# A change to a kernel

A Trainium2 kernel in Tile. Each change is traced through the code before it is run; then its result is given, and at the end why.

## The inputs

From the reference program:

~~~python
D_MODEL = 1024
BATCH = 1
SEQ = 1024
DEPTH = 1
D_MIX = D_MODEL
DIFF_WIDTH = D_MIX // 2
DIFF_HEADS = 4
DIFF_QK_DIM = 64
DIFF_V_DIM = DIFF_WIDTH // DIFF_HEADS
NSA_WIDTH = D_MIX - DIFF_WIDTH
NSA_HEADS = 8
NSA_HEAD_DIM = NSA_WIDTH // NSA_HEADS
NSA_KV_HEADS = 2
NSA_GROUP = NSA_HEADS // NSA_KV_HEADS
CMP_BLOCK = 32
CMP_STRIDE = 16
CMP_HIDDEN = 256
SEL_BLOCK = 64
SEL_TOPK = 8
N_LOCAL_BLOCKS = 2
FORCE_BONUS = 1000.0
WINDOW = 512
Q_BLOCK = 128
SEL_Q_BLOCK = 32
RMS_EPS = 1e-6
NEG_BIG = -1e30
COL_DIFF_Q = DIFF_HEADS * 2 * DIFF_QK_DIM
COL_DIFF_K = DIFF_HEADS * 2 * DIFF_QK_DIM
COL_DIFF_V = DIFF_WIDTH
COL_DIFF_Z = DIFF_WIDTH
COL_NSA_Q = NSA_WIDTH
COL_NSA_KV = 6 * NSA_KV_HEADS * NSA_HEAD_DIM
COL_NSA_Z = NSA_WIDTH
COL_NSA_GATE = 3 * NSA_HEADS
IN_COLS = COL_DIFF_Q + COL_DIFF_K + COL_DIFF_V + COL_DIFF_Z + COL_NSA_Q + COL_NSA_KV + COL_NSA_Z + COL_NSA_GATE
kernel_name = 'hymba_diffattn_nsa_block'
_drawn_inputs = setup_inputs
def setup_inputs(seed: int = 0) -> dict:
    key = jax.random.key(seed)
    ks = jax.random.split(key, 20)
    f32 = jnp.float32
    nrm = lambda k, shape, s: jax.random.normal(k, shape, f32) * s
    return {
        'x': nrm(ks[0], (BATCH, SEQ, D_MODEL), 1.0),
        'norm_g': 1.0 + nrm(ks[1], (DEPTH, D_MODEL), 0.02),
        'w_in': nrm(ks[2], (DEPTH, D_MODEL, IN_COLS), D_MODEL ** -0.5),
        'diff_q_norm_g': 1.0 + nrm(ks[3], (DEPTH, DIFF_QK_DIM), 0.02),
        'diff_k_norm_g': 1.0 + nrm(ks[4], (DEPTH, DIFF_QK_DIM), 0.02),
        'diff_lambda_q1': nrm(ks[5], (DEPTH, DIFF_QK_DIM), 0.1),
        'diff_lambda_k1': nrm(ks[6], (DEPTH, DIFF_QK_DIM), 0.1),
        'diff_lambda_q2': nrm(ks[7], (DEPTH, DIFF_QK_DIM), 0.1),
        'diff_lambda_k2': nrm(ks[8], (DEPTH, DIFF_QK_DIM), 0.1),
        'diff_subln_g': 1.0 + nrm(ks[9], (DEPTH, DIFF_V_DIM), 0.02),
        'nsa_q_norm_g': 1.0 + nrm(ks[10], (DEPTH, NSA_HEAD_DIM), 0.02),
        'nsa_k_norm_g': 1.0 + nrm(ks[11], (DEPTH, 3, NSA_HEAD_DIM), 0.02),
        'cmp_pos': nrm(ks[12], (DEPTH, 2, CMP_BLOCK, NSA_HEAD_DIM), 0.1),
        'cmp_w1': nrm(ks[13], (DEPTH, 2, CMP_BLOCK * NSA_HEAD_DIM, CMP_HIDDEN), (CMP_BLOCK * NSA_HEAD_DIM) ** -0.5),
        'cmp_b1': nrm(ks[14], (DEPTH, 2, CMP_HIDDEN), 0.01),
        'cmp_w2': nrm(ks[15], (DEPTH, 2, CMP_HIDDEN, NSA_HEAD_DIM), CMP_HIDDEN ** -0.5),
        'w_out': nrm(ks[16], (DEPTH, D_MIX, D_MODEL), D_MIX ** -0.5),
    }
def setup_inputs(seed=0):
    import zlib
    import numpy as np
    out = dict(_drawn_inputs(seed))
    spreads = {}
    factors = {'norm_g': 3.926,
     'diff_q_norm_g': 7.458,
     'diff_k_norm_g': 8.0,
     'diff_lambda_q1': 200.0,
     'diff_lambda_q2': 2.972,
     'diff_lambda_k2': 4.558,
     'diff_subln_g': 23.568,
     'nsa_q_norm_g': 8.0,
     'nsa_k_norm_g': 8.0,
     'cmp_pos': 5.695,
     'cmp_b1': 36.641}
    for name, (base, spread) in spreads.items():
        noise = np.random.default_rng([zlib.crc32(name.encode()), seed]).standard_normal(out[name].shape)
        drawn = base * np.exp(spread * noise) if base else spread * noise
        out[name] = __import__('jax').numpy.asarray(drawn.astype(out[name].dtype))
    for name, factor in factors.items():
        out[name] = (out[name] * factor).astype(out[name].dtype)
    return out
~~~

## The kernel

This version passes the check below.

~~~python
from contextlib import ExitStack
import concourse.bass as bass
import concourse.tile as tile
from concourse import mybir
from concourse.masks import make_identity
from concourse._compat import with_exitstack
F32 = mybir.dt.float32
F32R = mybir.dt.float32r
AF = mybir.ActivationFunctionType
ALU = mybir.AluOpType
AX = mybir.AxisListType
PSUM = bass.MemoryType.PSUM
DRAM = bass.MemoryType.DRAM
T = 1024
NT = 8
EPS = 1e-6
BIG = 1e30
LAM_INIT = 0.8 - 0.6
NSA_SLOPE = [2.0 ** -(h + 1) for h in range(8)]
DIFF_SLOPE = [2.0 ** -(2 * (h + 1)) for h in range(4)]
C_DQ, C_DK, C_DV, C_DZ, C_NQ, C_NKV, C_NZ, C_NG = 0, 512, 1024, 1536, 2048, 2560, 3328, 3840
@with_exitstack
def block_kernel(ctx: ExitStack, tc: tile.TileContext, x, norm_g, w_in, dq_g, dk_g, lq1, lk1, lq2, lk2,
                 sub_g, nq_g, nk_g, cmp_pos, cmp_w1, cmp_b1, cmp_w2, w_out, out):
    nc = tc.nc
    x = x[0]
    out = out[0]
    w_in = w_in[0]
    w_out = w_out[0]
    const = ctx.enter_context(tc.tile_pool(name="const", bufs=1))
    small = ctx.enter_context(tc.tile_pool(name="small", bufs=4))
    dram = ctx.enter_context(tc.tile_pool(name="dram", bufs=1, space=DRAM))
    psS = ctx.enter_context(tc.tile_pool(name="psS", bufs=2, space=PSUM))
    banks = {}
    def psum_split(stack, nt, na):
        banks["T"] = stack.enter_context(tc.tile_pool(name="psT", bufs=nt, space=PSUM))
        banks["A"] = stack.enter_context(tc.tile_pool(name="psA", bufs=na, space=PSUM))
    def bcast(src, n):
        return bass.AP(tensor=src.tensor, offset=src.offset, ap=[[0, 128], [1, n]])
    def column(src, off, n):
        return bass.AP(tensor=src.tensor, offset=src.offset + off, ap=[[1, n], [1, 1]])
    def S_tile():
        return psS.tile([128, 1024], F32, tag="S", name="S")
    def T_tile():
        return banks["T"].tile([128, 512], F32, tag="T", name="Tp")
    def A_tile():
        return banks["A"].tile([128, 512], F32, tag="A", name="A")
    ident = const.tile([128, 128], F32, name="ident")
    make_identity(nc, ident)
    neghalf = const.tile([128, 16], F32, name="neghalf")
    nc.gpsimd.memset(neghalf, -0.5)
    gains = const.tile([128, 6], F32, name="gains")
    G_NQ, G_KC, G_KS, G_KW, G_DQ, G_DK = (gains[:, i:i + 1] for i in range(6))
    nfac = const.tile([128, 8], F32, name="nfac")
    dfac = const.tile([128, 8], F32, name="dfac")
    for h in range(8):
        nc.gpsimd.memset(nfac[:, h:h + 1], 0.125 / NSA_SLOPE[h])
        nc.gpsimd.memset(dfac[:, h:h + 1], 0.125 / DIFF_SLOPE[h // 2])
    CM = const.tile([128, 120], F32, name="CM")
    nc.gpsimd.memset(CM, 0.0)
    nc.gpsimd.affine_select(CM, CM, pattern=[[-16, 120]], compare_op=ALU.is_ge, fill=-BIG, base=16 * 56 - 31,
                            channel_multiplier=1)
    rowok = const.tile([128, 1], F32, name="rowok")
    nc.gpsimd.memset(rowok, 1.0)
    nc.gpsimd.affine_select(rowok, rowok, pattern=[[0, 1]], compare_op=ALU.is_ge, fill=0.0, base=-31,
                            channel_multiplier=1)
    bonus = const.tile([128, 4, 16], F32, name="bonus")
    nc.gpsimd.memset(bonus, 0.0)
    for i in range(4):
        for half in range(2):
            b = bonus[64 * half:64 * half + 64, i]
            blk = 2 * (i + 4) + half
            if blk < 15:
                nc.gpsimd.memset(b[:, blk + 1:16], -1.0)
            nc.gpsimd.memset(b[:, blk - 1:blk + 1], 1000.0)
            nc.gpsimd.memset(b[:, 0:1], 1000.0)
    q_d = {n: dram.tile([NT, 64, 8, 128], F32, name=f"{n}_d") for n in ("nq", "dq")}
    kh_d = {n: dram.tile([nb, 128, T], F32R, name=f"{n}h_d") for n, nb in (("nk", 2), ("dk", 4))}
    kl_d = {n: dram.tile([nb, 128, T], F32R, name=f"{n}l_d") for n, nb in (("nk", 2), ("dk", 4))}
    kv_d = dram.tile([2, 128, T], F32, name="kv_d")
    v_d = dram.tile([128, 2, NT, 128], F32, name="v_d")
    dv_d = dram.tile([NT, 128, 512], F32, name="dv_d")
    dz_d = dram.tile([NT, 128, 512], F32, name="dz_d")
    nz_d = dram.tile([128, 4, T], F32, name="nz_d")
    xa_d = dram.tile([NT, 128, 1024], F32, name="xa_d")
    neglam = const.tile([128, 1], F32, name="neglam")
    sub_b = const.tile([128, 128], F32, name="sub_b")
    def load_consts(xp):
        nc.sync.dma_start(sub_b, bcast(sub_g, 128))
        for i, (src, off) in enumerate(((nq_g, 0), (nk_g, 0), (nk_g, 64), (nk_g, 128), (dq_g, 0), (dk_g, 0))):
            for j in range(2):
                nc.sync.dma_start(gains[64 * j:64 * j + 64, i:i + 1], column(src, off, 64))
        lamv = xp.tile([128, 4, 64], F32, name="lamv")
        for i, s in enumerate((lq1, lk1, lq2, lk2)):
            nc.sync.dma_start(lamv[:, i], bcast(s, 64))
        lprod = xp.tile([128, 2, 64], F32, name="lprod")
        nc.vector.tensor_tensor(lprod, lamv[:, 0:4:2], lamv[:, 1:4:2], op=ALU.mult)
        lsum = const.tile([128, 2], F32, name="lsum")
        nc.vector.tensor_reduce(lsum, lprod, axis=AX.X, op=ALU.add)
        nc.scalar.activation(lsum, lsum, AF.Exp)
        nc.vector.tensor_scalar(neglam, lsum[:, 1:2], lsum[:, 0:1], -LAM_INIT, op0=ALU.subtract, op1=ALU.add)
    kcK = const.tile([128, 128], F32R, name="kcK")
    vcbd = const.tile([128, 128], F32, name="vcbd")
    gates = const.tile([128, NT, 24], F32, name="gates")
    nc.vector.memset(vcbd, 0.0)
    def rms_heads(pool, ps, n, fac, dup=False):
        qn = pool.tile([128, 512], F32, tag="qn", name="qn", bufs=3)
        w = n * 64
        nc.scalar.activation(qn[:, :w], ps, AF.Square)
        ss = small.tile([128, 8], F32, tag="ss", name="ss")
        nc.vector.tensor_reduce(ss[:, :n], qn[:, :w].rearrange("p (n d) -> p n d", d=64), axis=AX.X, op=ALU.add)
        nc.vector.tensor_scalar(ss[:, :n], ss[:, :n], 1.0 / 64, EPS, op0=ALU.mult, op1=ALU.add)
        r = small.tile([128, 8], F32, tag="r", name="r")
        nc.gpsimd.tensor_tensor(r[:, :n], ss[:, :n], neghalf[:, :n], op=ALU.pow)
        if fac is not None:
            nc.vector.tensor_tensor(r[:, :n], r[:, :n], fac[:, :n], op=ALU.mult)
        if dup:
            nc.vector.tensor_tensor(qn[:, :2 * w].rearrange("p (n a d) -> p n a d", a=2, d=64),
                                    ps.rearrange("p (n o d) -> p n o d", d=64, o=1).to_broadcast([128, n, 2, 64]),
                                    r[:, :n, None, None].to_broadcast([128, n, 2, 64]), op=ALU.mult)
        else:
            nc.vector.tensor_tensor(qn[:, :w].rearrange("p (n d) -> p n d", d=64),
                                    ps.rearrange("p (n d) -> p n d", d=64),
                                    r[:, :n, None].to_broadcast([128, n, 64]), op=ALU.mult)
        return qn
    def transposed(src, nb):
        Tp = T_tile()
        for b in range(nb):
            nc.tensor.transpose(Tp[:, 128 * b:128 * b + 128], src[:, 128 * b:128 * b + 128], ident)
        return Tp[:, :nb * 128].rearrange("p (b t) -> p b t", t=128)
    def silu_into(pool, dst, z, n):
        e = pool.tile([128, 512], F32, tag="e", name="e", bufs=2)
        e = e[:, :n]
        nc.scalar.activation(e, z, AF.Exp, scale=-1.0)
        nc.vector.tensor_scalar_add(e, e, 1.0)
        nc.vector.reciprocal(e, e)
        nc.vector.tensor_tensor(dst, e, z, op=ALU.mult)
    with ExitStack() as p1:
        psum_split(p1, 2, 2)
        big = p1.enter_context(tc.tile_pool(name="p1big", bufs=1))
        wr = p1.enter_context(tc.tile_pool(name="p1r", bufs=4))
        wA = p1.enter_context(tc.tile_pool(name="p1a", bufs=1))
        ctxB, ctxS = ExitStack(), ExitStack()
        wB = ctxB.enter_context(tc.tile_pool(name="p1b", bufs=1, side="right"))
        st = ctxS.enter_context(tc.tile_pool(name="p1s", bufs=2))
        xh = big.tile([128, 8, T], F32R, name="xh")
        xl = big.tile([128, 8, T], F32R, name="xl")
        acc_n = [0]
        def acc_tile():
            acc_n[0] += 1
            return A_tile() if acc_n[0] % 2 else S_tile()[:, :512]
        def load_w(wk, c0, c1, extra=None, perm=False):
            n = c1 - c0
            hi = wk.tile([128, 8, 512], F32R, tag="whi", name="whi")
            lo = wk.tile([128, 8, 512], F32R, tag="wlo", name="wlo")
            for k in range(8):
                raw = wr.tile([128, 512], F32, tag="raw", name="raw")
                nc.sync.dma_start(raw[:, :n], w_in[128 * k:128 * k + 128, c0:c1])
                m = n
                if extra is not None:
                    m = n + extra[1] - extra[0]
                    nc.sync.dma_start(raw[:, n:m], w_in[128 * k:128 * k + 128, extra[0]:extra[1]])
                h_, l_, r_ = hi[:, k, :m], lo[:, k, :m], raw[:, :m]
                if perm:
                    h_ = h_.rearrange("p (g k d) -> p k g d", g=4, k=2)
                    l_ = l_.rearrange("p (g k d) -> p k g d", g=4, k=2)
                    r_ = r_.rearrange("p (k g d) -> p k g d", g=4, k=2)
                nc.scalar.activation(h_, r_, AF.Copy)
                nc.gpsimd.tensor_tensor(l_, r_, h_.bitcast(F32), op=ALU.subtract)
            return hi, lo
        def mm_tokens(hi, lo, tt, n):
            A = acc_tile()
            t0 = 128 * tt
            for k in range(8):
                a, b = xh[:, k, t0:t0 + 128], xl[:, k, t0:t0 + 128]
                nc.tensor.matmul(A[:, :n], a, hi[:, k, :n], start=(k == 0), stop=False)
                nc.tensor.matmul(A[:, :n], a, lo[:, k, :n], start=False, stop=False)
                nc.tensor.matmul(A[:, :n], b, hi[:, k, :n], start=False, stop=(k == 7))
            return A
        def k_pairs(kn, nb, g, name, b0, tt):
            K3 = transposed(kn, nb)
            kh = st.tile([128, 4, 128], F32R, tag="kh", name="kh")[:, :nb]
            kl = st.tile([128, 4, 128], F32R, tag="kl", name="kl")[:, :nb]
            nc.scalar.activation(kh, K3, AF.Copy, scale=g)
            nc.vector.scalar_tensor_tensor(kl, K3, g, kh.bitcast(F32), op0=ALU.mult, op1=ALU.subtract)
            for t, d in ((kh, kh_d), (kl, kl_d)):
                nc.sync.dma_start(d[name][b0:b0 + nb, :, 128 * tt:128 * tt + 128].rearrange("b p t -> p b t").bitcast(F32),
                                  t.bitcast(F32))
        def load_x(xp, tt):
            xt = xp.tile([128, T], F32, tag="xt", name="xt", bufs=3)
            nc.sync.dma_start(xt, x[128 * tt:128 * tt + 128])
            if tt == 0:
                nc.sync.dma_start(ng_b, bcast(norm_g, 1024))
            xs = xp.tile([128, T], F32, tag="xs", name="xs", bufs=1)
            ss = small.tile([128, 1], F32, tag="xss", name="xss")
            nc.scalar.activation(xs, xt, AF.Square, accum_out=ss)
            nc.vector.tensor_scalar(ss, ss, 1.0 / T, EPS, op0=ALU.mult, op1=ALU.add)
            r = small.tile([128, 1], F32, tag="xr", name="xr")
            nc.gpsimd.tensor_tensor(r, ss, neghalf[:, :1], op=ALU.pow)
            nc.vector.scalar_tensor_tensor(xt, xt, r, ng_b, op0=ALU.mult, op1=ALU.mult)
            t0 = 128 * tt
            for hf in range(2):
                X3 = transposed(xt[:, 512 * hf:512 * hf + 512], 4)
                k = slice(4 * hf, 4 * hf + 4)
                nc.scalar.activation(xh[:, k, t0:t0 + 128], X3, AF.Copy)
                nc.vector.tensor_tensor(xl[:, k, t0:t0 + 128], X3, xh[:, k, t0:t0 + 128].bitcast(F32), op=ALU.subtract)
        with ExitStack() as pc:
            xp = pc.enter_context(tc.tile_pool(name="xp", bufs=1))
            ng_b = xp.tile([128, 1024], F32, name="ng_b")
            load_x(xp, 0)
            load_x(xp, 1)
            w_c0 = load_w(wB, C_NKV, C_NKV + 384)
            for tt in range(NT):
                if tt + 2 < NT:
                    load_x(xp, tt + 2)
                if tt == 0:
                    load_consts(xp)
                t0 = 128 * tt
                if tt == 3:
                    w_c1 = load_w(wA, C_NKV + 384, C_NKV + 768, extra=(C_NG, C_NG + 24))
                A = mm_tokens(*w_c0, tt, 384)
                raw = st.tile([128, 512], F32, tag="qn", name="kvraw", bufs=3)
                nc.scalar.activation(raw[:, :256], A[:, :256], AF.Copy)
                kn = rms_heads(st, A[:, 256:384], 2, None)
                kvt = st.tile([128, 4, 128], F32, tag="z", name="kvt")[:, :2]
                nc.vector.tensor_copy(kvt, transposed(raw, 2))
                nc.sync.dma_start(kv_d[:, :, t0:t0 + 128].rearrange("b p t -> p b t"), kvt)
                k_pairs(kn, 1, G_KS, "nk", 0, tt)
        w_nq = load_w(wB, C_NQ, C_NQ + 512)
        for tt in range(NT):
            A = mm_tokens(*w_c1, tt, 408)
            v = st.tile([128, 2, 128], F32, tag="z", name="v")
            nc.scalar.activation(v[:, 0], A[:, 0:128], AF.Copy)
            nc.scalar.activation(v[:, 1], A[:, 256:384], AF.Copy)
            nc.sync.dma_start(v_d[:, :, tt], v)
            nc.scalar.activation(gates[:, tt], A[:, 384:408], AF.Exp, scale=-1.0)
            nc.vector.tensor_scalar_add(gates[:, tt], gates[:, tt], 1.0)
            nc.vector.reciprocal(gates[:, tt], gates[:, tt])
            kn = rms_heads(st, A[:, 128:256], 2, None)
            k_pairs(kn, 1, G_KW, "nk", 1, tt)
        def q_chunk(w, fac, g, dst, cmp_parts=False):
            for tt in range(NT):
                if cmp_parts:
                    if tt == 0:
                        flats = [cmp_flat(0), cmp_flat(1)]
                    if tt in (1, 4):
                        hT = cmp_hidden(tt // 4, flats[tt // 4])
                    if tt in (3, 6):
                        cmp_out(tt // 6, hT)
                qn = rms_heads(st, mm_tokens(*w, tt, 512), 8, fac)
                qT = st.tile([128, 4, 128], F32, tag="z", name="qT")
                nc.scalar.activation(qT, transposed(qn, 4), AF.Copy, scale=g)
                for a in range(2):
                    nc.sync.dma_start(dst[tt].rearrange("d (b a) t -> a d b t", a=2)[a], qT[64 * a:64 * a + 64])
        w_nz = load_w(wA, C_NZ, C_NZ + 512, perm=True)
        cctx = ExitStack()
        cp = cctx.enter_context(tc.tile_pool(name="cmp", bufs=1))
        pos_sb = cp.tile([128, 2, 16], F32, name="pos_sb")
        b1_sb = cp.tile([128, 2, 2], F32, name="b1_sb")
        w2_sb = cp.tile([128, 2, 2, 64], F32, name="w2_sb")
        with nc.allow_non_contiguous_dma(reason="small"):
            for i in range(2):
                nc.sync.dma_start(pos_sb[:, i], cmp_pos[0, i].rearrange("(a h) d -> (h d) a", h=2))
                nc.sync.dma_start(b1_sb[:, i], cmp_b1[0, i].rearrange("(a p) -> p a", p=128))
                nc.sync.dma_start(w2_sb[:, i], cmp_w2[0, i].rearrange("(a p) d -> p a d", p=128))
        def cmp_flat(i):
            flat = cp.tile([128, 16, 2, 64], F32, tag="flat", name="flat", bufs=2)
            nc.vector.memset(flat[:, :, :, 63:64], 0.0)
            for j in range(2):
                kvT = cp.tile([128, T], F32, tag="kvT", name="kvT")
                for half in range(2):
                    P = slice(64 * half, 64 * half + 64)
                    nc.sync.dma_start(kvT[P], kv_d[i, 64 * j:64 * j + 64])
                    base = kvT[P, half:half + 1]
                    src = bass.AP(tensor=base.tensor, offset=base.offset, ap=[list(base.ap[0]), [2, 16], [16, 63]])
                    nc.vector.tensor_tensor(flat[P, :, j, 0:63], src,
                                            pos_sb[P, i, :, None].to_broadcast([64, 16, 63]), op=ALU.add)
            return flat
        def cmp_hidden(i, flat):
            S = S_tile()
            for q2 in range(8):
                w1 = cp.tile([128, 2, 256], F32, tag="w1", name="w1", bufs=4)
                nc.sync.dma_start(w1, cmp_w1[0, i, 256 * q2:256 * q2 + 256].rearrange("(a p) n -> p a n", p=128))
                for a in range(2):
                    l2 = 2 * q2 + a
                    for nh in range(2):
                        nc.tensor.matmul(S[:, 512 * nh:512 * nh + 128], w1[:, a, 128 * nh:128 * nh + 128],
                                         flat[:, l2].rearrange("p k c -> p (k c)"), start=(l2 == 0), stop=(l2 == 15))
            z = cp.tile([128, 2, 128], F32, tag="cz", name="cz")
            for nh in range(2):
                nc.vector.tensor_scalar_add(z[:, nh], S[:, 512 * nh:512 * nh + 128], b1_sb[:, i, nh:nh + 1])
            hT = cp.tile([128, 2, 128], F32, tag="hT", name="hT")
            silu_into(st, hT.rearrange("p a c -> p (a c)"), z.rearrange("p a c -> p (a c)"), 256)
            return hT
        def cmp_out(i, hT):
            A = T_tile()
            for nh in range(2):
                nc.tensor.matmul(A[:, :64], hT[:, nh], w2_sb[:, i, nh], start=(nh == 0), stop=(nh == 1))
            if i == 0:
                kn = rms_heads(st, A[:, :64], 1, None, dup=True)
                K3 = transposed(kn, 1)[:, 0]
                nc.scalar.activation(kcK, K3, AF.Copy, scale=G_KC)
                nc.vector.scalar_tensor_tensor(kcK[64:128], K3[64:128], G_KC[64:128], kcK[64:128].bitcast(F32),
                                               op0=ALU.mult, op1=ALU.subtract)
            else:
                for j in range(2):
                    nc.vector.tensor_copy(vcbd[64 * j:64 * j + 64, 64 * j:64 * j + 64], A[64 * j:64 * j + 64, :64])
        q_chunk(w_nq, nfac, G_NQ, q_d["nq"], cmp_parts=True)
        cctx.close()
        hi, lo = w_nz
        w_dk = load_w(wB, C_DK, C_DK + 512)
        for th in range(2):
            for g in range(4):
                A = acc_tile()
                for k in range(8):
                    a, b = hi[:, k, 128 * g:128 * g + 128], lo[:, k, 128 * g:128 * g + 128]
                    m = slice(512 * th, 512 * th + 512)
                    nc.tensor.matmul(A, a, xh[:, k, m], start=(k == 0), stop=False)
                    nc.tensor.matmul(A, a, xl[:, k, m], start=False, stop=False)
                    nc.tensor.matmul(A, b, xh[:, k, m], start=False, stop=(k == 7))
                zt = st.tile([128, 512], F32, tag="z", name="zt")
                silu_into(st, zt, A, 512)
                nc.sync.dma_start(nz_d[:, g, 512 * th:512 * th + 512], zt)
        w_dq = load_w(wA, C_DQ, C_DQ + 512)
        for tt in range(NT):
            kn = rms_heads(st, mm_tokens(*w_dk, tt, 512), 8, None)
            k_pairs(kn, 4, G_DK, "dk", 0, tt)
        w_dz = load_w(wB, C_DZ, C_DZ + 512)
        q_chunk(w_dq, dfac, G_DQ, q_d["dq"])
        w_dv = load_w(wA, C_DV, C_DV + 512)
        for tt in range(NT):
            A = mm_tokens(*w_dz, tt, 512)
            zt = st.tile([128, 512], F32, tag="z", name="zt")
            silu_into(st, zt, A, 512)
            z3 = zt.rearrange("p (h d) -> p h d", h=4)
            nc.vector.tensor_tensor(z3, z3, sub_b[:, None, :].to_broadcast([128, 4, 128]), op=ALU.mult)
            nc.sync.dma_start(dz_d[tt], zt)
        ctxS.close()
        ctxB.close()
        sh = ctx.enter_context(tc.tile_pool(name="attn", bufs=2, side="right"))
        D = sh.tile([128, 1024], F32, name="D", bufs=1)
        nc.gpsimd.iota(D, pattern=[[1, 1024]], base=-896, channel_multiplier=-1, allow_small_or_imprecise_dtypes=True)
        nc.gpsimd.affine_select(D, D, pattern=[[-1, 1024]], compare_op=ALU.is_ge, fill=-BIG, base=896,
                                channel_multiplier=1)
        def q_stack(src):
            q = sh.tile([128, 8, 128], F32, tag="q", name="q", bufs=1)
            for a in range(2):
                nc.sync.dma_start(q[64 * a:64 * a + 64], src)
            QH = sh.tile([128, 8, 128], F32R, tag="QH", name="QH")
            QL = sh.tile([128, 8, 128], F32R, tag="QL", name="QL")
            nc.scalar.activation(QH, q, AF.Copy)
            nc.gpsimd.tensor_tensor(QL, q, QH.bitcast(F32), op=ALU.subtract)
            return QH, QL
        def k_load(dst, name, m, n=T):
            b, a = divmod(m, 2)
            for i, d in enumerate((kh_d, kl_d)):
                nc.sync.dma_start(dst[64 * i:64 * i + 64].bitcast(F32), d[name][b, 64 * a:64 * a + 64].bitcast(F32))
        def P_tile():
            return sh.tile([128, 1024], F32, tag="P", name="P", bufs=8)
        def softmax_head(QH, QL, h, K, bias, slope, n, ssum, P):
            S = S_tile()
            for c in range(0, n, 512):
                m = min(512, n - c)
                nc.tensor.matmul(S[:, c:c + m], QH[:, h], K[:, c:c + m], start=True, stop=False)
                nc.tensor.matmul(S[:, c:c + m], QL[:, h], K[:, c:c + m], start=False, stop=True)
            nm = small.tile([128, 1], F32, tag="nm", name="nm", bufs=8)
            nc.vector.tensor_tensor_reduce(out=P[:, :n], in0=S[:, :n], in1=bias, scale=-slope, scalar=3e38,
                                           op0=ALU.add, op1=ALU.min, accum_out=nm)
            nc.scalar.activation(P[:, :n], P[:, :n], AF.Exp, scale=-1.0, bias=nm, accum_out=ssum)
            return P
        def load_w_out(pool, raws, k0):
            woh = pool.tile([128, 4, 1024], F32R, name="woh")
            wol = pool.tile([128, 4, 1024], F32R, name="wol")
            for k in range(4):
                for nh in range(2):
                    c = slice(512 * nh, 512 * nh + 512)
                    raw = raws.tile([128, 512], F32, tag="wraw", name="wraw", bufs=2)
                    if k0 == 0:
                        nc.sync.dma_start(raw, w_out[128 * k:128 * k + 128, c])
                    else:
                        for j in range(2):
                            r0 = 512 + 256 * j + 64 * k
                            nc.sync.dma_start(raw[64 * j:64 * j + 64], w_out[r0:r0 + 64, c])
                    nc.scalar.activation(woh[:, k, c], raw, AF.Copy)
                    nc.gpsimd.tensor_tensor(wol[:, k, c], raw, woh[:, k, c].bitcast(F32), op=ALU.subtract)
            return woh, wol
        def out_proj(pool, ch, cl, wo, src, dst, xbufs):
            woh, wol = wo
            xt = pool.tile([128, 1024], F32, tag="xt", name="xt", bufs=xbufs)
            nc.sync.dma_start(xt, src)
            for nh in range(2):
                A = A_tile()
                c = slice(512 * nh, 512 * nh + 512)
                for k in range(4):
                    nc.tensor.matmul(A, ch[:, k], woh[:, k, c], start=(k == 0), stop=False)
                    nc.tensor.matmul(A, ch[:, k], wol[:, k, c], start=False, stop=False)
                    nc.tensor.matmul(A, cl[:, k], woh[:, k, c], start=False, stop=(k == 3))
                nc.vector.tensor_tensor(xt[:, c], A, xt[:, c], op=ALU.add)
                nc.sync.dma_start(dst[:, c], xt[:, c])
        evac_n = [0]
        def evac(Tp, n=512, every=4):
            pT = sh.tile([128, 512], F32, tag="pT", name="pT", bufs=4)
            evac_n[0] += 1
            if evac_n[0] % every == 0:
                nc.vector.tensor_copy(pT[:, :n], Tp[:, :n])
            else:
                nc.scalar.activation(pT[:, :n], Tp[:, :n], AF.Copy)
            return pT
        dkA = sh.tile([128, 4, T], F32R, name="dkA", bufs=1)
        nctx = ExitStack()
        nkp = nctx.enter_context(tc.tile_pool(name="nkp", bufs=1, side="right"))
        nsaK = nkp.tile([128, 4, T], F32R, name="nsaK")
        q_first = q_stack(q_d["nq"][0])
        for m in (2, 3, 0, 1):
            k_load(nsaK[:, m], "nk", m)
        for tt in range(NT):
            A = mm_tokens(*w_dv, tt, 512)
            v = wr.tile([128, 512], F32, tag="raw", name="v")
            nc.scalar.activation(v, A, AF.Copy)
            nc.sync.dma_start(dv_d[tt], v)
    with ExitStack() as p2:
        psum_split(p2, 2, 2)
        keep = p2.enter_context(tc.tile_pool(name="p2k", bufs=1))
        st = p2.enter_context(tc.tile_pool(name="p2s", bufs=2))
        vsw = keep.tile([128, 2, NT, 128], F32, name="vsw")
        nc.sync.dma_start(vsw, v_d)
        W = keep.tile([128, 640], F32, name="W")
        nc.gpsimd.iota(W, pattern=[[1, 640]], base=-512, channel_multiplier=-1, allow_small_or_imprecise_dtypes=True)
        nc.gpsimd.affine_select(W, W, pattern=[[-1, 640]], compare_op=ALU.is_ge, fill=-BIG, base=512,
                                channel_multiplier=1)
        nc.gpsimd.affine_select(W, W, pattern=[[1, 640]], compare_op=ALU.is_gt, fill=-BIG, base=0,
                                channel_multiplier=-1)
        def cmp_branch(qt):
            t0 = 128 * qt
            rep = None
            QH, QL = q_first if qt == 0 else q_stack(q_d["nq"][qt])
            nzt = st.tile([128, 4, 128], F32, tag="nzt", name="nzt")
            after = nc.sync.dma_start(nzt, nz_d[:, :, t0:t0 + 128])
            if 4 <= qt:
                with tc.issue_after(after.ins):
                    k_load(dkA[:, qt - 4], "dk", qt - 4)
            gate = gates[:, qt].rearrange("p (b k g) -> p b g k", b=3, k=2)
            C = T_tile()
            C4 = C.rearrange("p (g k c) -> p g k c", g=4, k=2)
            u = st.tile([128, 4, 2, 64], F32, tag="u", name="u", bufs=1)
            nm = small.tile([128, 4, 2], F32, tag="cnm", name="cnm")
            for g in range(4):
                for j in range(2):
                    h = 4 * j + g
                    kc = kcK[:, 64 * j:64 * j + 64]
                    nc.tensor.matmul(C4[:, g, j], QH[:, h], kc, start=True, stop=False)
                    nc.tensor.matmul(C4[:, g, j], QL[:, h], kc, start=False, stop=True)
            for g in range(4):
                for j in range(2):
                    nc.vector.tensor_tensor_reduce(out=u[:, g, j], in0=C4[:, g, j],
                                                   in1=CM[:, 56 - 8 * qt:120 - 8 * qt],
                                                   scale=-NSA_SLOPE[4 * j + g], scalar=3e38, op0=ALU.add, op1=ALU.min,
                                                   accum_out=nm[:, g, j:j + 1])
            nc.vector.tensor_tensor(u, u, nm[:, :, :, None].to_broadcast([128, 4, 2, 64]), op=ALU.subtract)
            pc = st.tile([128, 4, 2, 64], F32, tag="pc", name="pc")
            nc.scalar.activation(pc, u, AF.Exp, scale=-1.0)
            cs = small.tile([128, 4, 2], F32, tag="cs", name="cs")
            nc.vector.tensor_reduce(cs, pc, axis=AX.X, op=ALU.add)
            nc.vector.reciprocal(cs, cs)
            if qt == 0:
                nc.vector.tensor_scalar_mul(cs, cs, rowok)
            cg = small.tile([128, 4, 2], F32, tag="cg", name="cg")
            if qt >= 4:
                nc.vector.tensor_tensor(pc, pc, cs[:, :, :, None].to_broadcast([128, 4, 2, 64]), op=ALU.mult)
                nc.vector.tensor_copy(cg, gate[:, 0])
            else:
                nc.vector.tensor_tensor(cg, cs, gate[:, 0], op=ALU.mult)
            pg = st.tile([128, 4, 2, 64], F32, tag="pg", name="pg")
            nc.gpsimd.tensor_tensor(pg, pc, cg[:, :, :, None].to_broadcast([128, 4, 2, 64]), op=ALU.mult)
            if qt >= 4:
                pk = small.tile([128, 2, 64], F32, tag="pk", name="pk", bufs=2)
                nc.vector.tensor_reduce(pk, pc.rearrange("p g k c -> p k c g"), axis=AX.X, op=ALU.add)
                sc = small.tile([128, 2, 16], F32, tag="sc", name="sc", bufs=2)
                pk4 = pk.rearrange("p k (j r) -> p k j r", r=4)
                nc.vector.tensor_reduce(sc, pk4, axis=AX.X, op=ALU.add)
                nc.vector.tensor_tensor(sc[:, :, 1:16], sc[:, :, 1:16], pk4[:, :, 0:15, 3], op=ALU.add)
                nc.vector.tensor_tensor(sc, sc, bonus[:, qt - 4][:, None, :].to_broadcast([128, 2, 16]), op=ALU.add)
                rep = small.tile([128, 2, 16], F32, tag="rep", name="rep", bufs=2)
                for j in range(2):
                    m8 = small.tile([128, 8], F32, tag="m8", name="m8")
                    nc.vector.max(m8, sc[:, j])
                    nc.vector.match_replace(rep[:, j], in_to_replace=m8, in_values=sc[:, j], imm_value=-1e9)
                nc.vector.tensor_tensor(rep, rep, sc, op=ALU.is_equal)
            return QH, QL, nzt, gate, pg, rep
        nxt = cmp_branch(0)
        wo_n = load_w_out(keep, st, 4)
        pending = None
        for qt in range(NT):
            t0 = 128 * qt
            nk = t0 + 128
            QH, QL, nzt, gate, pg, rep = nxt
            Tp = T_tile()
            for g in range(4):
                nc.tensor.transpose(Tp[:, 128 * g:128 * g + 128], pg[:, g].rearrange("p k c -> p (k c)"), ident)
            pT = st.tile([128, 512], F32, tag="pcT", name="pcT", bufs=1)
            nc.scalar.activation(pT, Tp, AF.Copy)
            O = A_tile()
            nc.tensor.matmul(O, vcbd, pT, start=True, stop=False)
            if qt + 1 < NT:
                nxt = cmp_branch(qt + 1)
            for br in (1, 0):
                k0 = max(0, qt - 4) if br == 1 else 0
                w0 = 128 * k0
                n = nk - w0
                if br == 1:
                    biases = [W[:, 640 - n:640]] * 2
                else:
                    biases = [D[:, 896 - t0:1024]] * 2
                    if qt >= 4:
                        nb = 2 * (qt + 1)
                        for j in range(2):
                            bs = st.tile([128, 1024], F32, tag="bs", name="bs", bufs=2)
                            nc.vector.scalar_tensor_tensor(
                                bs[:, :n].rearrange("p (b r) -> p b r", r=64),
                                rep[:, j, :nb, None].to_broadcast([128, nb, 64]), -BIG,
                                D[:, 896 - t0:1024].rearrange("p (b r) -> p b r", r=64), op0=ALU.mult, op1=ALU.add)
                            biases[j] = bs[:, :n]
                for gp in range(2):
                    ssum = small.tile([128, 2, 2], F32, tag="ssum", name="ssum")
                    Ps = {}
                    for g2 in range(2):
                        for j in range(2):
                            h = 4 * j + 2 * gp + g2
                            Ps[g2, j] = softmax_head(QH, QL, h, nsaK[:, (2 if br else 0) + j, w0:w0 + n], biases[j],
                                                     NSA_SLOPE[h], n, ssum[:, g2, j:j + 1],
                                                     st.tile([128, 640], F32, tag="Pw", name="Pw", bufs=8) if br else P_tile())
                    nc.vector.reciprocal(ssum, ssum)
                    nc.vector.tensor_tensor(ssum, ssum, gate[:, 2 if br else 1, 2 * gp:2 * gp + 2], op=ALU.mult)
                    for g2 in range(2):
                        for j in range(2):
                            P = Ps[g2, j]
                            nc.gpsimd.tensor_scalar(P[:, :n], P[:, :n], ssum[:, g2, j:j + 1], 1.0, op0=ALU.mult,
                                                    op1=ALU.mult)
                    for kt in range(n // 128):
                        Tp = T_tile()
                        for j in range(2):
                            for g2 in range(2):
                                c = 256 * j + 128 * g2
                                nc.tensor.transpose(Tp[:, c:c + 128], Ps[g2, j][:, 128 * kt:128 * kt + 128], ident)
                        pT = evac(Tp)
                        last = br == 0 and gp == 1 and kt == n // 128 - 1
                        for j in range(2):
                            nc.tensor.matmul(O[64 * j:64 * j + 64, 256 * gp:256 * gp + 256],
                                             vsw[:, br, k0 + kt, 64 * j:64 * j + 64], pT[:, 256 * j:256 * j + 256],
                                             start=False, stop=last)
            if pending:
                out_proj(*pending)
            nc.vector.tensor_tensor(nzt, O.rearrange("p (g q) -> p g q", g=4), nzt, op=ALU.mult)
            ch = st.tile([128, 4, 128], F32R, tag="ch", name="ch")
            cl = st.tile([128, 4, 128], F32R, tag="cl", name="cl")
            nc.scalar.activation(ch, nzt, AF.Copy)
            nc.gpsimd.tensor_tensor(cl, nzt, ch.bitcast(F32), op=ALU.subtract)
            pending = (st, ch, cl, wo_n, x[t0:t0 + 128], xa_d[qt], 1)
        out_proj(*pending)
    nctx.close()
    with ExitStack() as p3:
        psum_split(p3, 2, 2)
        big = p3.enter_context(tc.tile_pool(name="p3big", bufs=1))
        st = p3.enter_context(tc.tile_pool(name="p3s", bufs=1))
        right = p3.enter_context(tc.tile_pool(name="p3r", bufs=1, side="right"))
        dv = right.tile([128, NT, 512], F32, name="dv")
        dkB = big.tile([128, 4, T], F32R, name="dkB")
        for tt in range(NT):
            nc.sync.dma_start(dv[:, tt], dv_d[tt])
        for m in range(4):
            k_load(dkB[:, m], "dk", 4 + m)
        wo_d = load_w_out(big, st, 0)
        def loads(qt):
            Q = q_stack(q_d["dq"][qt])
            gz = st.tile([128, 512], F32, tag="gz", name="gz")
            nc.sync.dma_start(gz, dz_d[qt])
            return *Q, gz
        def finish(sq, qt):
            T3 = transposed(sq, 4)
            ch = st.tile([128, 4, 128], F32R, tag="ch", name="ch", bufs=2)
            cl = st.tile([128, 4, 128], F32R, tag="cl", name="cl", bufs=2)
            nc.scalar.activation(ch, T3, AF.Copy)
            nc.vector.tensor_tensor(cl, T3, ch.bitcast(F32), op=ALU.subtract)
            out_proj(st, ch, cl, wo_d, xa_d[qt], out[128 * qt:128 * qt + 128], 2)
        post = None
        nxt = loads(NT - 1)
        for qt in reversed(range(NT)):
            t0 = 128 * qt
            n = t0 + 128
            QH, QL, gz = nxt
            if qt:
                nxt = loads(qt - 1)
            O = A_tile()
            for h in range(4):
                if h == 3 and post:
                    finish(*post)
                ssum = small.tile([128, 2], F32, tag="dsum", name="dsum")
                P0, P1 = (softmax_head(QH, QL, 2 * h + m, (dkA if h < 2 else dkB)[:, 2 * (h % 2) + m, :n], D[:, 896 - t0:1024], DIFF_SLOPE[h], n,
                                       ssum[:, m:m + 1],
                                       st.tile([128, 1024], F32, tag="P2", name="P2", bufs=7) if h % 2 else P_tile())
                          for m in range(2))
                nc.vector.reciprocal(ssum, ssum)
                nc.gpsimd.tensor_scalar(P1[:, :n], P1[:, :n], ssum[:, 1:2], neglam, op0=ALU.mult, op1=ALU.mult)
                nc.vector.scalar_tensor_tensor(P0[:, :n], P0[:, :n], ssum[:, 0:1], P1[:, :n],
                                               op0=ALU.mult, op1=ALU.add)
                for k4 in range(0, qt + 1, 4):
                    kn = min(4, qt + 1 - k4)
                    Tp = T_tile()
                    for k in range(kn):
                        nc.tensor.transpose(Tp[:, 128 * k:128 * k + 128], P0[:, 128 * (k4 + k):128 * (k4 + k) + 128], ident)
                    pT = evac(Tp, 128 * kn, 3)
                    for k in range(kn):
                        kt = k4 + k
                        nc.tensor.matmul(O[:, 128 * h:128 * h + 128], pT[:, 128 * k:128 * k + 128],
                                         dv[:, kt, 128 * h:128 * h + 128], start=(kt == 0), stop=(kt == qt))
            sq = st.tile([128, 512], F32, tag="sq", name="sq")
            nc.scalar.activation(sq, O, AF.Square)
            ss = small.tile([128, 4], F32, tag="oss", name="oss")
            nc.vector.tensor_reduce(ss, sq.rearrange("p (h d) -> p h d", h=4), axis=AX.X, op=ALU.add)
            nc.vector.tensor_scalar(ss, ss, 1.0 / 128, EPS, op0=ALU.mult, op1=ALU.add)
            r = small.tile([128, 4], F32, tag="orr", name="orr")
            nc.gpsimd.tensor_tensor(r, ss, neghalf[:, :4], op=ALU.pow)
            nc.vector.tensor_scalar_mul(r, r, 1.0 - LAM_INIT)
            nc.vector.tensor_tensor(sq.rearrange("p (h d) -> p h d", h=4), O.rearrange("p (h d) -> p h d", h=4),
                                    r[:, :, None].to_broadcast([128, 4, 128]), op=ALU.mult)
            nc.gpsimd.tensor_tensor(sq, sq, gz, op=ALU.mult)
            post = (sq, qt)
        finish(*post)
_INS = ['x', 'norm_g', 'w_in', 'diff_q_norm_g', 'diff_k_norm_g', 'diff_lambda_q1', 'diff_lambda_k1',
        'diff_lambda_q2', 'diff_lambda_k2', 'diff_subln_g', 'nsa_q_norm_g', 'nsa_k_norm_g',
        'cmp_pos', 'cmp_w1', 'cmp_b1', 'cmp_w2', 'w_out']
def kernel(**inputs):
    import numpy as np
    import concourse.bacc as bacc
    from concourse.bass_utils import run_bass_kernel_spmd
    nc = bacc.Bacc("TRN2", target_bir_lowering=False, num_devices=1)
    arrays, args = {}, []
    for name in _INS:
        a = np.ascontiguousarray(inputs[name])
        arrays[f"in_{name}_dram"] = a
        args.append(nc.dram_tensor(f"in_{name}_dram", a.shape, mybir.dt.from_np(a.dtype), kind="ExternalInput").ap())
    args.append(nc.dram_tensor("out_0_dram", (1, T, 1024), F32, kind="ExternalOutput").ap())
    with tile.TileContext(nc, schedule_with_timeline_sim=True) as tc:
        block_kernel(tc, *args)
    r = run_bass_kernel_spmd(nc, [arrays], core_ids=[0])
    return r.results[0]["out_0_dram"]
~~~

## The check

Each version is built for the chip and then run in the instruction-level simulator with its race detector on. The run must end, and the outputs must be finite and agree with the reference within bounds. A version can fail by a data race, a semaphore race, a deadlock, NaN or inf, wrong values, a read of memory that it has not written, or a refusal by the build. The simulator fills memory that was never written with NaN and refuses most reads of bytes that still belong to an earlier tile. Tile gives a tile its slot at its first write; tiles of one tag take their slots in the order in which the code first writes them, while other ready work may be reordered; a deadlock over slots is found when the kernel is built. The race detector takes semaphore waits and drains, with what follows from them, as order. Queue order serves between TensorE's matmuls and transposes, except in the row-tile case below; on another engine it does not order a compute instruction's write after an earlier compute instruction's read, whatever the distance. It also counts as data races, when nothing orders them, two engines on one PSUM bank and 32-partition quadrant, reads included; two matmuls from different row tiles of one tiling mode into one bank and quadrant; and two Pool instructions in which different Q7 cores both read or both write the same 16 partitions, the cores being counted from each operand's start partition. A wait on an engine's compute instruction covers its earlier compute instructions. Most reads of SBUF or PSUM bytes last written under another tensor's name are refused, padding included.

## Change 1, to the kernel above

~~~diff
--- before.py
+++ after.py
@@ -18,6 +18,8 @@
 LAM_INIT = 0.8 - 0.6
 NSA_SLOPE = [2.0 ** -(h + 1) for h in range(8)]
 DIFF_SLOPE = [2.0 ** -(2 * (h + 1)) for h in range(4)]
+NSA_PAIRS = slice(0, 4), slice(4, 8)
+DIFF_PAIRS = slice(0, 8, 2), slice(1, 8, 2)
 C_DQ, C_DK, C_DV, C_DZ, C_NQ, C_NKV, C_NZ, C_NG = 0, 512, 1024, 1536, 2048, 2560, 3328, 3840
 @with_exitstack
 def block_kernel(ctx: ExitStack, tc: tile.TileContext, x, norm_g, w_in, dq_g, dk_g, lq1, lk1, lq2, lk2,
@@ -300,8 +302,10 @@
                 kn = rms_heads(st, A[:, :64], 1, None, dup=True)
                 K3 = transposed(kn, 1)[:, 0]
                 nc.scalar.activation(kcK, K3, AF.Copy, scale=G_KC)
-                nc.vector.scalar_tensor_tensor(kcK[64:128], K3[64:128], G_KC[64:128], kcK[64:128].bitcast(F32),
-                                               op0=ALU.mult, op1=ALU.subtract)
+                for j in range(2):
+                    P, c = slice(64 - 64 * j, 128 - 64 * j), slice(64 * j, 64 * j + 64)
+                    nc.vector.scalar_tensor_tensor(kcK[P, c], K3[P, c], G_KC[P], kcK[P, c].bitcast(F32),
+                                                   op0=ALU.mult, op1=ALU.subtract)
             else:
                 for j in range(2):
                     nc.vector.tensor_copy(vcbd[64 * j:64 * j + 64, 64 * j:64 * j + 64], A[64 * j:64 * j + 64, :64])
@@ -342,32 +346,43 @@
         nc.gpsimd.iota(D, pattern=[[1, 1024]], base=-896, channel_multiplier=-1, allow_small_or_imprecise_dtypes=True)
         nc.gpsimd.affine_select(D, D, pattern=[[-1, 1024]], compare_op=ALU.is_ge, fill=-BIG, base=896,
                                 channel_multiplier=1)
-        def q_stack(src):
+        def q_stack(src, pairs):
             q = sh.tile([128, 8, 128], F32, tag="q", name="q", bufs=1)
             for a in range(2):
                 nc.sync.dma_start(q[64 * a:64 * a + 64], src)
             QH = sh.tile([128, 8, 128], F32R, tag="QH", name="QH")
-            QL = sh.tile([128, 8, 128], F32R, tag="QL", name="QL")
+            QL = sh.tile([128, 4, 128], F32R, tag="QL", name="QL")
             nc.scalar.activation(QH, q, AF.Copy)
-            nc.gpsimd.tensor_tensor(QL, q, QH.bitcast(F32), op=ALU.subtract)
+            for a, hs in enumerate(pairs):
+                P = slice(64 * a, 64 * a + 64)
+                nc.gpsimd.tensor_tensor(QL[P], q[P, hs], QH[P, hs].bitcast(F32), op=ALU.subtract)
             return QH, QL
         def k_load(dst, name, m, n=T):
             b, a = divmod(m, 2)
-            for i, d in enumerate((kh_d, kl_d)):
+            for i, d in enumerate((kl_d, kh_d) if a else (kh_d, kl_d)):
                 nc.sync.dma_start(dst[64 * i:64 * i + 64].bitcast(F32), d[name][b, 64 * a:64 * a + 64].bitcast(F32))
         def P_tile():
             return sh.tile([128, 1024], F32, tag="P", name="P", bufs=8)
-        def softmax_head(QH, QL, h, K, bias, slope, n, ssum, P):
-            S = S_tile()
+        def softmax_pair(QH, QL, i, heads, slopes, Ks, biases, n, ssums, Ps):
+            if n <= 512:
+                S = S_tile()
+                S = S[:, :512], S[:, 512:]
+            else:
+                S = S_tile(), S_tile()
+            for a in range(2):
+                for c in range(0, n, 512):
+                    m = min(512, n - c)
+                    nc.tensor.matmul(S[a][:, c:c + m], QH[:, heads[a]], Ks[a][:, c:c + m], start=True, stop=False)
             for c in range(0, n, 512):
                 m = min(512, n - c)
-                nc.tensor.matmul(S[:, c:c + m], QH[:, h], K[:, c:c + m], start=True, stop=False)
-                nc.tensor.matmul(S[:, c:c + m], QL[:, h], K[:, c:c + m], start=False, stop=True)
-            nm = small.tile([128, 1], F32, tag="nm", name="nm", bufs=8)
-            nc.vector.tensor_tensor_reduce(out=P[:, :n], in0=S[:, :n], in1=bias, scale=-slope, scalar=3e38,
-                                           op0=ALU.add, op1=ALU.min, accum_out=nm)
-            nc.scalar.activation(P[:, :n], P[:, :n], AF.Exp, scale=-1.0, bias=nm, accum_out=ssum)
-            return P
+                for a in range(2):
+                    P = slice(64 * a, 64 * a + 64)
+                    nc.tensor.matmul(S[a][:, c:c + m], QL[P, i], Ks[a][P, c:c + m], start=False, stop=True)
+            for a in range(2):
+                nm = small.tile([128, 1], F32, tag="nm", name="nm", bufs=8)
+                nc.vector.tensor_tensor_reduce(out=Ps[a][:, :n], in0=S[a][:, :n], in1=biases[a], scale=-slopes[a],
+                                               scalar=3e38, op0=ALU.add, op1=ALU.min, accum_out=nm)
+                nc.scalar.activation(Ps[a][:, :n], Ps[a][:, :n], AF.Exp, scale=-1.0, bias=nm, accum_out=ssums[a])
         def load_w_out(pool, raws, k0):
             woh = pool.tile([128, 4, 1024], F32R, name="woh")
             wol = pool.tile([128, 4, 1024], F32R, name="wol")
@@ -410,7 +425,7 @@
         nctx = ExitStack()
         nkp = nctx.enter_context(tc.tile_pool(name="nkp", bufs=1, side="right"))
         nsaK = nkp.tile([128, 4, T], F32R, name="nsaK")
-        q_first = q_stack(q_d["nq"][0])
+        q_first = q_stack(q_d["nq"][0], NSA_PAIRS)
         for m in (2, 3, 0, 1):
             k_load(nsaK[:, m], "nk", m)
         for tt in range(NT):
@@ -433,7 +448,7 @@
         def cmp_branch(qt):
             t0 = 128 * qt
             rep = None
-            QH, QL = q_first if qt == 0 else q_stack(q_d["nq"][qt])
+            QH, QL = q_first if qt == 0 else q_stack(q_d["nq"][qt], NSA_PAIRS)
             nzt = st.tile([128, 4, 128], F32, tag="nzt", name="nzt")
             after = nc.sync.dma_start(nzt, nz_d[:, :, t0:t0 + 128])
             if 4 <= qt:
@@ -449,7 +464,8 @@
                     h = 4 * j + g
                     kc = kcK[:, 64 * j:64 * j + 64]
                     nc.tensor.matmul(C4[:, g, j], QH[:, h], kc, start=True, stop=False)
-                    nc.tensor.matmul(C4[:, g, j], QL[:, h], kc, start=False, stop=True)
+                    P = slice(64 * j, 64 * j + 64)
+                    nc.tensor.matmul(C4[:, g, j], QL[P, g], kc[P], start=False, stop=True)
             for g in range(4):
                 for j in range(2):
                     nc.vector.tensor_tensor_reduce(out=u[:, g, j], in0=C4[:, g, j],
@@ -525,10 +541,11 @@
                     Ps = {}
                     for g2 in range(2):
                         for j in range(2):
-                            h = 4 * j + 2 * gp + g2
-                            Ps[g2, j] = softmax_head(QH, QL, h, nsaK[:, (2 if br else 0) + j, w0:w0 + n], biases[j],
-                                                     NSA_SLOPE[h], n, ssum[:, g2, j:j + 1],
-                                                     st.tile([128, 640], F32, tag="Pw", name="Pw", bufs=8) if br else P_tile())
+                            Ps[g2, j] = st.tile([128, 640], F32, tag="Pw", name="Pw", bufs=8) if br else P_tile()
+                        g = 2 * gp + g2
+                        softmax_pair(QH, QL, g, (g, 4 + g), (NSA_SLOPE[g], NSA_SLOPE[4 + g]),
+                                     [nsaK[:, 2 * br + j, w0:w0 + n] for j in range(2)], biases, n,
+                                     [ssum[:, g2, j:j + 1] for j in range(2)], [Ps[g2, j] for j in range(2)])
                     nc.vector.reciprocal(ssum, ssum)
                     nc.vector.tensor_tensor(ssum, ssum, gate[:, 2 if br else 1, 2 * gp:2 * gp + 2], op=ALU.mult)
                     for g2 in range(2):
@@ -571,7 +588,7 @@
             k_load(dkB[:, m], "dk", 4 + m)
         wo_d = load_w_out(big, st, 0)
         def loads(qt):
-            Q = q_stack(q_d["dq"][qt])
+            Q = q_stack(q_d["dq"][qt], DIFF_PAIRS)
             gz = st.tile([128, 512], F32, tag="gz", name="gz")
             nc.sync.dma_start(gz, dz_d[qt])
             return *Q, gz
@@ -595,10 +612,10 @@
                 if h == 3 and post:
                     finish(*post)
                 ssum = small.tile([128, 2], F32, tag="dsum", name="dsum")
-                P0, P1 = (softmax_head(QH, QL, 2 * h + m, (dkA if h < 2 else dkB)[:, 2 * (h % 2) + m, :n], D[:, 896 - t0:1024], DIFF_SLOPE[h], n,
-                                       ssum[:, m:m + 1],
-                                       st.tile([128, 1024], F32, tag="P2", name="P2", bufs=7) if h % 2 else P_tile())
-                          for m in range(2))
+                P0, P1 = (st.tile([128, 1024], F32, tag="P2", name="P2", bufs=7) if h % 2 else P_tile() for m in range(2))
+                softmax_pair(QH, QL, h, (2 * h, 2 * h + 1), [DIFF_SLOPE[h]] * 2,
+                             [(dkA if h < 2 else dkB)[:, 2 * (h % 2) + m, :n] for m in range(2)],
+                             [D[:, 896 - t0:1024]] * 2, n, [ssum[:, m:m + 1] for m in range(2)], (P0, P1))
                 nc.vector.reciprocal(ssum, ssum)
                 nc.gpsimd.tensor_scalar(P1[:, :n], P1[:, :n], ssum[:, 1:2], neglam, op0=ALU.mult, op1=ALU.mult)
                 nc.vector.scalar_tensor_tensor(P0[:, :n], P0[:, :n], ssum[:, 0:1], P1[:, :n],
~~~

### Trace

1. The hunks, in order.
- Constants: `NSA_PAIRS` holds heads 0-3 and 4-7; `DIFF_PAIRS` holds even and odd heads.
- `cmp_out`: the lo overwrite of `kcK` becomes two 64×64 blocks.
- `q_stack`: `QL` shrinks to [128,4,128] and is written by two Pool instructions, one per partition half.
- `k_load`: odd `m` puts lo on partitions 0-63 and hi on 64-127.
- `softmax_pair`: two heads per call, tag "S" (bufs=2, two banks each), with 64-row `QL` matmuls.
- `cmp_branch`: the second matmul into `C4[:, g, j]` becomes `QL[P, g]` × `kc[P]`.
- Call sites: in phases 2 and 3 `P` tiles are named before the call; `pairs` is passed in phases 1, 2 and 3.

2. `kcK`. The activation writes hi over all [128,128]; `dup=True` makes both partition halves of `K3` equal. For j=0, P=64:128 and c=0:64 become lo. For j=1, P=0:64 and c=64:128 become lo. Columns 0:64 are thus [hi;lo] and columns 64:128 are [lo;hi].
`QH[:, h]` holds the same hi on both halves, so its product gives qh·(kh+kl) in either order. `kc[P]` with P=64j:64j+64 reads hi in both cases: j=0 takes rows 0:64 of columns 0:64, j=1 takes rows 64:128 of columns 64:128.
The SBUF inputs `G_KC[P]` and `kcK[P, c]` start on the same partition, and `K3` is the single PSUM input. `G_KC` is filled on both halves by `gains[64 * j:64 * j + 64, i:i + 1]`. The two blocks are disjoint, so this hunk closes.

3. `q_stack`. For a=0, `QL[0:64]` gets the lo of `pairs[0]`; for a=1, `QL[64:128]` gets the lo of `pairs[1]`. Shapes are [64,4,128] on all three operands, and every byte of `QL` is written under its own name.
Do different Q7 cores touch the same 16 partitions in two Pool instructions? The check counts cores from each operand's start partition. The a=0 instruction maps partitions 0-63 to cores 0-3. The a=1 instruction maps partitions 64-127 to cores 0-3. These two share no partition.
Across calls, `q` has one slot and `QH`, `QL` have two. Partitions 64-127 of a slot are always touched with the same mapping. Between two calls the DMA rewrites `q` after both reads, and the next Pool read waits on the DMA and on the activation, which orders the calls. All operands start at 0 or all at 64. No conflict arises among the `q_stack` instructions.

4. `k_load` against its readers. NSA: `nsaK[:, 2 * br + j]` has m=2br+j, so b=br and a=j. For j=0 hi sits on 0:64; for j=1 hi sits on 64:128. `Ks[a][P]` with P=64a:64a+64 is hi for both.
`QL[P, g]` is head g for a=0 and head 4+g for a=1, matching `heads=(g, 4 + g)`. The index `2 * br + j` equals the old `(2 if br else 0) + j`.
Diff: `dkA[:, qt - 4]` loads m=0..3 and `dkB[:, m]` loads 4+m, so the parity of the slot equals a. `QL[0:64, h]` is head 2h and `QL[64:128, h]` is head 2h+1, matching `(2 * h, 2 * h + 1)`. Only the ql·kl term is dropped, a product of two small residues. The values are consistent.

5. PSUM in `softmax_pair`. The lines `QL[P, i], Ks[a][P, c:c + m]` have 64 contraction rows: a=0 uses row tile 0, a=1 uses row tile 64. Both write all 128 output partitions. Do they share a bank?
- n=128 (qt=0) up to n=512 (qt=3): `S[:, :512]` is fp32 columns 0-511, the first 2 KiB bank; `S[:, 512:]` is the second bank. Each bank receives one row tile only.
- n=640 (window, qt≥4): two tiles, with c=0 and c=512 on four distinct banks.
- n=1024 (qt=7): the same four banks.
Each bank sees one `start=True` followed by one accumulation, so no written-bits are cleared under an open group. Across slot reuse, the vector read of `S[a]` stands between old and new writers.

6. Slots. With n>512 both "S" slots are live at once. The next call needs them released by the two `tensor_tensor_reduce` reads, which need `nm` (bufs=8) and `Ps`. "Pw" and "P" have 8 slots and 4 are used per gp; "P2" has 7 and 2 are used per head. No other "S" user lies inside phases 2 and 3. The first-write order of `Ps` is unchanged. No cycle forms, and SBUF shrinks by 2 KiB per `QL` slot.

7. PSUM in `cmp_branch`. `C = T_tile()` is [128,512] fp32, 2048 bytes per partition, one bank. `C4[:, g, j]` is columns 128g+64j to 128g+64j+64. The TensorE queue runs as follows:
- g=0, j=0: full 128-row matmul into columns 0:64 with start; then `QL[0:64, 0]` × `kc[0:64]` into 0:64, row tile 0.
- g=0, j=1: full matmul into 64:128; then `QL[64:128, 0]` × `kc[64:128]` into 64:128, row tile 64.
- g=2: the same into 256:320 and 320:384.
- g=3: the same into 384:448 and 448:512.
The stationary operand has 128 columns, so every one of these writes all four quadrants of the one bank.

8. Are the row-tile-0 write and the row-tile-64 write ordered? Both are 64-row matmuls with 128 columns, the same tiling mode, in different row tiles, into one bank and every quadrant. The Trainium skill, "PSUM — Partial Sum Buffer", states that different row tiles cannot access one bank at the same time, that software must synchronise them, and that such a pair raises the collision error.
Tile gives two TensorE instructions queue order only, and row tiles are safe only when each has its own PSUM tile; here both use `C`. The check accepts queue order except across row tiles of one tiling mode in one bank and quadrant.
Could the full matmul between them supply order? It is one more TensorE instruction on the same queue, with no semaphore wait or drain. At qt=0, `QH`, `QL` and `kcK` were produced in phase 1, and none of their producers follows the j=0 matmul. The first reader of `C`, the `tensor_tensor_reduce`, comes after all sixteen matmuls. No printed line puts a wait between the two row tiles, so the pair meets the check's definition of a data race.

9. Written-bits in `C`. Each `start=True` clears the bits of the bank after the previous group has ended. The following 64-row matmul adds onto columns that its own first matmul has just set. In queue order the sums are right.

10. Legality. In each 64-row matmul the stationary and moving operands start on the same partition, 0 or 64, as the Trainium skill, "TensorE: Matmul & The Clock Gate", requires for the tile position. Whether the builder takes float32r with 64 rows is not shown, and the Trainium skill does not say.

11. Weighing. Indices, values, slots and the banks of `softmax_pair` close in steps 2-6. The fault of steps 7-8 is present on every schedule and is met in `cmp_branch(0)`, the first use of `QL`. A build refusal of the float32r row tile would come earlier, but no printed line supports it. The remaining doubt is whether the detector takes the intervening full-array matmul as order. The forecast is a PSUM bank race on `C` between row tiles 0 and 64.

Verdict before the run: it fails with a data race (chance of passing: 24 in 100).

### Result

The version failed with a data race.

~~~text
PsumBankConflict: PSUM bank conflict (core 0): PE WRITE(Tp_3454) and the earlier PE WRITE(Tp_3454) both use PSUM bank 4, partitions 0-31, and nothing orders them: the earlier instruction is PE instruction #1799 and engine PE is only synchronized with PE instructions through #1701. PSUM collision: two Tensor Engine matmuls from different row tiles (stationary operands at SBUF partitions 0 and 64, tiling mode 64x128) write the same PSUM bank quadrant (partitions 0-127 and 0-127) without ordering. The PE array runs different row tiles of one tiling mode concurrently; on trn2 this is NRT error 1004 (PSUM_COLLISION) at 4 or more fp32 columns per matmul and silently wrong sums at 1-2 columns.
Prior Instruction I-3458 :  PE Matmult wait:S[Pool_49]>=163 out=[dt.float32@Tp_3454_set:[[512, 128], [1, 64]]] in=[dt.float32r@kcK_139_set:[[128, 64], [1, 64]], dt.float32r@QL_3189_set:[[512, 64], [1, 128]]] start_tensor_calc=False stop_tensor_calc=True tile_size=(64, 128) tile_position=(0, 0) 
Current Instruction I-3460 :  PE Matmult wait:S[Pool_49]>=164 out=[dt.float32@Tp_3454_set+64:[[512, 128], [1, 64]]] in=[dt.float32r@kcK_139_set+8256:[[128, 64], [1, 64]], dt.float32r@QL_3189_set+32768:[[512, 64], [1, 128]]] start_tensor_calc=False stop_tensor_calc=True tile_size=(64, 128) tile_position=(64, 0) 
~~~

## Trying a fix

Steps 7 and 8 found this: I-3458, at `tile_position=(0, 0)`, and I-3460, at `(64, 0)`, write columns 0-63 and 64-127 of `C`, named Tp_3454, in PSUM bank 4. The repair must give each `j` its own bank; an S tile has two.

~~~diff
--- before.py
+++ after.py
@@ -456,6 +456,6 @@
                     k_load(dkA[:, qt - 4], "dk", qt - 4)
             gate = gates[:, qt].rearrange("p (b k g) -> p b g k", b=3, k=2)
-            C = T_tile()
-            C4 = C.rearrange("p (g k c) -> p g k c", g=4, k=2)
+            C = S_tile()
+            C4 = C.rearrange("p (k g c) -> p g k c", k=2, c=64)
             u = st.tile([128, 4, 2, 64], F32, tag="u", name="u", bufs=1)
             nm = small.tile([128, 4, 2], F32, tag="cnm", name="cnm")
~~~

`C4[:, g, j]` now starts at column 512j+64g, so row tile 0 stays in the first bank and row tile 64 in the second; only written columns are read. The PSUM total is unchanged. `cmp_branch` now shares the two S slots with `softmax_pair`, but its reads need no later S tile, so no slot cycle is expected. The half-partition Pool writes of `QL` are the main remaining doubt, since the run stopped early. Chance of passing: 82 in 100.

The patched version passed the check.

The run confirms that C's two row tiles no longer share a bank and that the S slots do not deadlock; the patched version was not run on a chip. The patch cures the fault and keeps the 64-row `QL` matmuls, with no wait added between row tiles. The word "must" in the try is too strong: a real wait between the row tiles would also serve. It gives up a separate tag: `cmp_branch` now takes one of the two S slots from `softmax_pair`. No other printed place needs mending.

## Why change 1 failed

The rule comes from the message and from the Trainium skill, "PSUM — Partial Sum Buffer": different row tiles may not access one bank at once, and software must synchronise them. The original kernel also packed all heads into `C`, but with 128-row matmuls only, where queue order serves.

Harm on a chip is unsettled: overlapping row tiles raise error 1004 at 4 or more columns and these write 64, but whether the full-array matmul written between them prevents the overlap was not run.

The trace in hindsight. Steps 7 and 8 decided it, with the right bank, pair and rule. Two phrases in step 8 are false. "row tiles are safe only when each has its own PSUM tile" is too strict: in the patched version both row tiles write one S tile, in separate banks, and it passes. The other is "No printed line puts a wait between the two row tiles". The read of `QL[P, g]` gives I-3460 a wait on Pool, likely for the a=1 write of `QL`; it does not cover the earlier matmul, so the finding stands. The list in step 7 leaves out g=1, which writes 128:192 and 192:256 in the same way.

The failing run settles both open doubts: the builder accepts 64-row float32r matmuls (step 10), and the detector does not take the full-array matmul as order (step 11). The trace named no second fault; the patched version keeps `softmax_pair` and `q_stack` and passes, in line with steps 3 to 6. The call is likely `cmp_branch(0)`; the message does not print qt.

To carry over. When a change puts matmuls on different row tiles of one tiling mode, list the PSUM bank and the 32-partition quadrants of every such output at every call site. Two row tiles of one tiling mode need separate banks, separate quadrants, or, between them, a wait that covers the earlier matmul or an explicit drain; disjoint columns of one bank and quadrant are not enough.
